# A change to a kernel

A Trainium2 kernel in Tile. Each change is traced through the code before it is run; then its result is given, and at the end why.

## The inputs

From the reference program:

~~~python
D_MODEL = 1024
BATCH = 1
SEQ = 512
DEPTH = 1
CONV_CH = D_MODEL // 2
CONV_WIDTH = 31
N_HEADS = 8
HEAD_DIM = 64
ATTN_WIDTH = N_HEADS * HEAD_DIM
D_FF = ((8 * D_MODEL // 3 + 255) // 256) * 256
Q_BLOCK = 128
EPS = 1e-6
COL_SIZES = (2 * CONV_CH,
             ATTN_WIDTH,
             ATTN_WIDTH,
             ATTN_WIDTH,
             N_HEADS,
             D_MODEL,
             D_MODEL)
IN_COLS = sum(COL_SIZES)
COL_SPLITS = tuple(int(s) for s in np.cumsum(COL_SIZES)[:-1])
kernel_name = "hybrid_conformer_conv_fox_attention_swiglu"
_drawn_inputs = setup_inputs
def setup_inputs(seed: int = 0) -> dict:
    key = jax.random.key(seed)
    ks = jax.random.split(key, 20)
    f32 = jnp.float32
    def nrm(k, shape, fan_in):
        return jax.random.normal(k, shape, f32) * fan_in ** -0.5
    def gain(k, shape):
        return 1.0 + 0.02 * jax.random.normal(k, shape, f32)
    return {
        "x": jax.random.normal(ks[0], (BATCH, SEQ, D_MODEL), f32),
        "g_mix": gain(ks[1], (DEPTH, D_MODEL)),
        "w_in": nrm(ks[2], (DEPTH, D_MODEL, IN_COLS), D_MODEL),
        "b_forget": jax.random.uniform(ks[3], (DEPTH, N_HEADS), f32, 2.0, 5.0),
        "w_dw": nrm(ks[4], (DEPTH, CONV_WIDTH, CONV_CH), CONV_WIDTH),
        "b_dw": 0.02 * jax.random.normal(ks[5], (DEPTH, CONV_CH), f32),
        "g_conv_ln": gain(ks[6], (DEPTH, CONV_CH)),
        "b_conv_ln": 0.02 * jax.random.normal(ks[7], (DEPTH, CONV_CH), f32),
        "w_conv_out": nrm(ks[8], (DEPTH, CONV_CH, D_MODEL), CONV_CH),
        "g_q": gain(ks[9], (DEPTH, HEAD_DIM)),
        "g_k": gain(ks[10], (DEPTH, HEAD_DIM)),
        "w_attn_out": nrm(ks[11], (DEPTH, ATTN_WIDTH, D_MODEL), ATTN_WIDTH),
        "w_out": nrm(ks[12], (DEPTH, D_MODEL, D_MODEL), D_MODEL),
        "g_ffn": gain(ks[13], (DEPTH, D_MODEL)),
        "w_ffn_in": nrm(ks[14], (DEPTH, D_MODEL, 2 * D_FF), D_MODEL),
        "w_ffn_out": nrm(ks[15], (DEPTH, D_FF, D_MODEL), D_FF),
    }
def setup_inputs(seed=0):
    import zlib
    import numpy as np
    out = dict(_drawn_inputs(seed))
    spreads = {}
    factors = {'g_mix': 5.522,
     'b_dw': 10.492,
     'g_conv_ln': 20.209,
     'b_conv_ln': 48.698,
     'g_q': 8.0,
     'g_k': 8.0,
     'g_ffn': 10.351}
    for name, (base, spread) in spreads.items():
        noise = np.random.default_rng([zlib.crc32(name.encode()), seed]).standard_normal(out[name].shape)
        drawn = base * np.exp(spread * noise) if base else spread * noise
        out[name] = __import__('jax').numpy.asarray(drawn.astype(out[name].dtype))
    for name, factor in factors.items():
        out[name] = (out[name] * factor).astype(out[name].dtype)
    return out
~~~

## The kernel

This version passes the check below. Parts that the changes do not touch are left out, as marked.

~~~python
from contextlib import ExitStack, contextmanager
import concourse.bass as bass
import concourse.tile as tile
from concourse import mybir
from concourse._compat import with_exitstack
from concourse.masks import make_causal_mask, make_identity, make_upper_triangular
F32 = mybir.dt.float32
F32R = mybir.dt.float32r
BF16 = mybir.dt.bfloat16
AF = mybir.ActivationFunctionType
ALU = mybir.AluOpType
AX = mybir.AxisListType
P = 128
S = 512
NT = S // P
D = 1024
KT = D // P
CC = 512
NJ = CC // P
CW = 31
H = 8
HD = 64
AW = H * HD
DFF = 2816
NF = DFF // P
EPS = 1e-6
NEG = -1e30
A1, A2, Q0, K0, V0, GA0, GB0 = 0, 512, 1024, 1536, 2048, 2568, 3592
@with_exitstack
def hybrid_layer(ctx, tc, x, g_mix, w_in, b_forget, w_dw, b_dw, g_ln, b_ln, w_conv_out,
                 g_q, g_k, w_attn_out, w_out, g_ffn, w_ffn_in, w_ffn_out, out):
    nc = tc.nc
    A, G = nc.scalar, nc.gpsimd
# ... lines 34 to 44 stand in the diff
    def mx(n=512):
        return ps.tile([P, n], F32, tag="mx", name="mx")
# ... lines 47 to 53 stand in the diff
        return big.tile([P, 512], dt, tag="wk", bufs=4, name=name)
    def split(hi, lo, src):
        A.copy(hi, src)
        V.tensor_tensor(lo, src, hi.bitcast(F32), op=ALU.subtract)
    class Line:
        now = 0
        threads = []
        pe = ve = 0.0
        margin = 1000
        filler = None
        @classmethod
        def pe_adds(cls, ns):
            cls.pe += ns
            while cls.filler and cls.ve <= cls.pe - cls.margin:
                ve = cls.ve
                if next(cls.filler, True):
                    cls.filler = None
                cls.ve += min(ve - cls.pe, 0)
        @classmethod
        def ve_adds(cls, ns):
            cls.ve = max(cls.ve, cls.pe) + ns
        @classmethod
        def spawn(cls, gen, delay=0, order=0):
            th = [cls.now + delay, gen, order]
            cls.threads.append(th)
            return th
        @classmethod
        def step(cls, th):
            try:
                th[0] = cls.now + next(th[1])
            except StopIteration:
                cls.threads.remove(th)
# ... lines 86 to 92 left out
        def join(cls, *ths):
            for th in ths:
                while th in cls.threads:
                    cls.pe = max(cls.pe, cls.ve)
                    cls.step(th)
# ... lines 98 to 109 left out
    def v_adds(name, n, args):
        if name in ("tensor_reduce", "bn_stats"):
            n = 512
        Line.ve_adds((66 + n * (8 if name == "reciprocal" else 1)) / 0.96 + 20)
    def t_adds(name, n, args):
        if name == "transpose":
            Line.pe_adds(56 if args[0].dtype == F32R else 107)
        else:
            Line.pe_adds(max(n / 2.4, 107) if args[0].dtype == F32R else n / 0.6)
    V, T = Clocked(nc.vector, v_adds), Clocked(nc.tensor, t_adds)
    plan = []
    def add_group(w, kt, nk, c0, n, pair=None):
        first = len(plan)
        for k0 in range(0, kt, nk):
            plan.append(dict(w=w, k0=k0, nk=nk, c0=c0, n=n, pair=pair))
        return range(first, len(plan))
    ga1 = [add_group(w_in, KT, 4, A1 + j * P, P, A2 + j * P) for j in range(2)]
    ga2 = add_group(w_in, KT, 2, A1 + 256, 256, A2 + 256)
    gq = add_group(w_in, KT, 2, Q0, 512)
    gk = add_group(w_in, KT, 2, K0, 512)
    gv = [add_group(w_in, KT, 4, V0 + 256, 256 + H), add_group(w_in, KT, 4, V0, 256)]
    order_g = ((1, 0), (1, 1), (0, 0), (0, 1))
    gg = [add_group(w_in, KT, 2, (GA0, GB0)[wh] + g * 512, 512) for wh, g in order_g]
# ... lines 133 to 155 stand in the diff
            load(len(ready))
            raw = loaded[len(ready)]
            loaded[len(ready)] = None
# ... lines 159 to 165 stand in the diff
        load(i + 2 + RAW)
        d = plan[i]
        return ready[i][0], ready[i][1], d["k0"], d["nk"]
    def mm3(o, l_hi, l_lo, r_hi, r_lo, first, last):
        T.matmul(o, l_hi, r_hi, start=first, stop=False)
        T.matmul(o, l_hi, r_lo, start=False, stop=False)
        T.matmul(o, l_lo, r_hi, start=False, stop=last)
    def t_block(o, ch, col, r_of, k_end, passes=(0, 1, 2), by_k=True):
        hi, lo, k0, nk = ch
        if by_k and passes == (0, 1, 2):
            order = [(kk, p) for kk in range(nk) for p in passes]
        else:
            order = [(kk, p) for p in passes for kk in range(nk)]
        for kk, p in order:
            T.matmul(o, (hi, hi, lo)[p][:, kk, col:col + P], r_of(k0 + kk)[p == 1],
                     start=k0 + kk == 0 and p == 0, stop=k0 + kk == k_end and p == 2)
    def t_group(group, cols, r_of, done, before=None):
        bank = [acc() for _ in cols]
        k_end = plan[group[-1]]["k0"] + plan[group[-1]]["nk"] - 1
        for i in group:
            ch = chunk(i)
            if before:
                before(i)
            for s, col in enumerate(cols):
                t_block(bank[s], ch, col, r_of, k_end)
                if i == group[-1]:
                    done(s, bank)
                Line.tick()
    def n_group(group, l_of, done, tail=1, accs=acc):
        n = plan[group[0]]["n"]
        bank = [accs(n) for _ in range(NT)]
        k_end = plan[group[-1]]["k0"] + plan[group[-1]]["nk"] - 1
        def one(ch, t):
            hi, lo, k0, nk = ch
            for kk in range(nk):
                l_hi, l_lo = l_of(k0 + kk, t)
                mm3(bank[t], l_hi, l_lo, hi[:, kk, :], lo[:, kk, :], k0 + kk == 0, k0 + kk == k_end)
        body, last = group[:len(group) - tail], group[len(group) - tail:]
        for i in body:
            ch = chunk(i)
            for t in range(NT):
                one(ch, t)
                Line.tick()
        prepare(last[0] + 2)
        load(last[0] + 2 + RAW)
        chs = [ready[i] + (plan[i]["k0"], plan[i]["nk"]) for i in last]
        todo = [(t, ch) for t in range(NT) for ch in chs]
        for t, ch in todo:
            one(ch, t)
            if t == NT - 1 and (tail == 1 or ch is not chs[-1]):
                prepare(last[0] + 3 + [c is ch for c in chs].index(True))
            if ch is chs[-1]:
# ... lines 218 to 239 stand in the diff
        for c in (0, 512):
            nc.sync.dma_start(xt[t][:, c:c + 512], x[t * P:(t + 1) * P, c:c + 512])
    load_x(0)
    load_x(1)
    load(1)
    load_x(2)
# ... lines 246 to 253 stand in the diff
        return power(ms, n)
    def power(ms, n=1):
        r = sm.tile([P, n], F32, tag=f"rs{n}", bufs=4 if n == 1 else 2, name="rs")
        G.tensor_tensor(r, ms, nhalf[:, :n], op=ALU.pow)
        return r
    def half(tl, c):
        return tl[:, c * 512:c * 512 + 512]
    def mean_sq(dst, tl, c):
        junk = wk(BF16, name="junk")
        A.activation(junk, half(tl, c), AF.Square, scale=D ** -0.5, accum_out=dst[:, c:c + 1])
    def rstd2(ms2):
        ms = sm.tile([P, 1], F32, tag="ms1", name="ms")
        V.scalar_tensor_tensor(ms, ms2[:, 0:1], EPS, ms2[:, 1:2], op0=ALU.add, op1=ALU.add)
        return power(ms)
    def x_stats(t):
        ms2 = sm.tile([P, 2], F32, tag="ms2", name="ms2")
        for c in range(2):
            mean_sq(ms2, xt[t], c)
        return rstd2(ms2)
    def transpose4(src):
        pt = mx()
        for k in range(4):
            T.transpose(pt[:, k * P:(k + 1) * P], src[:, k * P:(k + 1) * P], ident)
        return pt
    def to_hT(t, c, pt, hi, lo):
        split(hi[:, c * 4:c * 4 + 4, t * P:(t + 1) * P], lo[:, c * 4:c * 4 + 4, t * P:(t + 1) * P],
              pt.rearrange("p (k c) -> p k c", c=P))
    def x_scale(t, c, inv):
        V.scalar_tensor_tensor(half(xt[t], c), half(xt[t], c), inv, g_ps[c], op0=ALU.mult, op1=ALU.mult)
# ... lines 283 to 289 left out
    def conv_in(j, p1, p2, c0=0, n=S):
# ... lines 291 to 296 left out
    def first_pairs(groups, r_hi, r_lo, late, done, early=None):
        (a0, a1), (b0, b1) = groups
        def ahead(i):
            prepare(i)
            load(i + RAW)
        ahead(a0)
        banks = {}
        for i, hf in ((a0, 0), (a1, 0), (b0, 0), (a0, 1), (a1, 1), (b0, 1), (b1, 0), (b1, 1)):
            if i in (a0, b0):
                banks[i, hf] = [(mx if (i, hf) == (b0, 1) else acc)(256) for _ in range(2)]
            bank = banks[i - plan[i]["k0"] // 4, hf]
            cs = slice(hf * 256, hf * 256 + 256)
            r_of = lambda k: (r_hi[:, k, cs], r_lo[:, k, cs])
            if (i, hf) == (a0, 1):
                late()
            passes = (0, 1, 2)
            ahead(i)
            ch = ready[i] + (plan[i]["k0"], plan[i]["nk"])
            if (i, hf) == (a0, 0):
                passes = (1, 2)
                for s in range(2):
                    t_block(bank[s], ch, s * P, r_of, KT - 1, (0,))
                if early:
                    early()
            if (i, hf) == (a1, 0):
                ahead(b0)
            for s in range(2):
                t_block(bank[s], ch, s * P, r_of, KT - 1, passes, by_k=hf == 1)
                if s and hf and i < b1:
                    ahead(b1 + (a0, a1, b0).index(i))
                if s and i in (a1, b1):
                    done(i == b1, bank, hf * 256, 256)
                Line.tick()
    inv = [x_stats(0), None, None, None]
    x_scale(0, 0, inv[0])
    pt0 = [transpose4(half(xt[0], 0))]
    inv[1] = x_stats(1)
    x_scale(0, 1, inv[0])
    x_scale(1, 0, inv[1])
    pt0.append(transpose4(half(xt[0], 1)))
    x_scale(1, 1, inv[1])
    to_hT(0, 0, pt0[0], hT_hi, hT_lo)
    pt1 = transpose4(half(xt[1], 0))
    prepare(0)
    to_hT(1, 0, pt1, hT_hi, hT_lo)
    to_hT(0, 1, pt0[1], hT_hi, hT_lo)
    def x_second():
        pt = transpose4(half(xt[1], 1))
        prepare(1)
        ms2 = sm.tile([P, 2], F32, tag="ms2", name="ms2")
        mean_sq(ms2, xt[2], 0)
        to_hT(1, 1, pt, hT_hi, hT_lo)
        mean_sq(ms2, xt[2], 1)
        inv[2] = rstd2(ms2)
        inv[3] = x_stats(3)
# ... lines 352 to 376 stand in the diff
    for j in range(NJ):
        T.transpose(pp[:, j * 34:(j + 1) * 34], prm_n[:, j * P:(j + 1) * P], ident[:34, :34])
    V.tensor_copy(prm.rearrange("p j c -> p (j c)"), pp[:, :NJ * 34])
    A.copy(trir, tri)
    V.tensor_tensor(gqk[:, 0, :], gqk[:, 0, :], gqk[:, 1, :], op=ALU.mult)
    V.tensor_scalar(gqk[:, 0, :], gqk[:, 0, :], HD ** -0.5, None, op0=ALU.mult)
    cv = [slot(name=f"cv{j}") for j in range(NJ)]
    def conv():
        for js in ((0, 1), (2, 3)):
            for tap in range(CW):
                for j in js:
                    yield False
                    if tap == 0:
                        V.tensor_scalar(cv[j][:, :S], apad[j][:, 0:S], prm[:, j, 0:1], prm[:, j, CW:CW + 1],
                                        op0=ALU.mult, op1=ALU.add)
                    else:
                        V.scalar_tensor_tensor(cv[j][:, :S], apad[j][:, tap:tap + S], prm[:, j, tap:tap + 1],
                                               cv[j][:, :S], op0=ALU.mult, op1=ALU.add)
    Line.filler = conv()
    def conv_done(s, bank):
        if s % 2:
            conv_in(2 + s // 2, bank[s - 1], bank[s])
    t_group(ga2, [0, 256, 128, 384], h_r, conv_done)
    def qk_done(dst):
        def done(t, b):
            A.copy(dst[:, t, :], b)
        return done
    def qk_norm(dst, gain):
        ssh = sm.tile([P, NT * H], F32, tag="ssh", bufs=2, name="ssh")
        for t in range(NT):
            sq = wk(name="sq")
            A.activation(sq, dst[:, t, :], AF.Square)
            yield 1
            V.tensor_reduce(ssh[:, t * H:(t + 1) * H], sq.rearrange("p (h d) -> p h d", d=HD), axis=AX.X, op=ALU.add)
        inv = rstd(ssh, 1.0 / HD, NT * H)
        yield 8
        for t in range(NT):
            d3 = dst[:, t, :].rearrange("p (h d) -> p h d", d=HD)
            V.tensor_tensor(d3, d3, inv[:, t * H:(t + 1) * H].unsqueeze(2).to_broadcast([P, H, HD]), op=ALU.mult)
            if gain is not None:
                yield 1
                G.tensor_tensor(d3, d3, gain.unsqueeze(1).to_broadcast([P, H, HD]), op=ALU.mult)
            yield 1
    qn, kn = g8(name="qn"), g8(name="kn")
    n_group(gq, h_l, qk_done(qn))
    qn_th = Line.spawn(qk_norm(qn, gqk[:, 0, :]))
    n_group(gk, h_l, qk_done(kn))
# ... lines 424 to 430 stand in the diff
            n = 256 + H * g
            A.copy(raw[:, :n], b[:, :n])
            if g == 1:
                V.tensor_tensor(fz[:, t, :], raw[:, 256:256 + H], bf, op=ALU.add)
            src = raw[:, :256].rearrange("p (q b d) -> p q b d", b=2, d=HD)
            for odd in range(2):
                A.copy(v4(t, g)[:, :, odd, odd, :], src[:, :, odd, :])
            for odd in range(2):
# ... lines 439 to 446 stand in the diff
        az, e, t1, t2, sr, lf, pre, c_n = (part(scr, i) for i in range(8))
        V.tensor_scalar(az, fz, -1.0, None, op0=ALU.mult)
        V.tensor_tensor(az, az, fz, op=ALU.max)
        A.activation(e, az, AF.Exp, scale=-1.0)
        yield 2
        V.tensor_scalar(az, fz, 0.0, None, op0=ALU.min)
        V.tensor_scalar(t1, e, 2.0, None, op0=ALU.add)
        V.reciprocal(t1, t1)
        V.tensor_tensor(t1, t1, e, op=ALU.mult)
        V.tensor_tensor(t2, t1, t1, op=ALU.mult)
        V.tensor_scalar(sr, t2, 1.0 / 15, None, op0=ALU.mult)
        for n in (13, 11, 9, 7, 5, 3):
            V.scalar_tensor_tensor(sr, sr, 1.0 / n, t2, op0=ALU.add, op1=ALU.mult)
        V.scalar_tensor_tensor(sr, sr, 1.0, t1, op0=ALU.add, op1=ALU.mult)
        V.scalar_tensor_tensor(lf, sr, -2.0, az, op0=ALU.mult, op1=ALU.add)
        V.memset(pre[:, 0, :], 0.0)
        for t in range(1, NT):
            V.tensor_tensor(pre[:, t, :], pre[:, t - 1, :], lf[:, t - 1, :], op=ALU.add)
        lf_hi, lf_lo, pr_hi, pr_lo = (part(scr_r, i) for i in range(4))
        split(lf_hi, lf_lo, lf)
        split(pr_hi, pr_lo, pre)
        yield 4
        co = mx()[:, :NT * H]
        fl2 = lambda a_: a_.rearrange("p t h -> p (t h)")
        T.matmul(co, trir, fl2(lf_hi), start=True, stop=False)
        T.matmul(co, trir, fl2(lf_lo), start=False, stop=False)
        T.matmul(co, onesr, fl2(pr_hi), start=False, stop=False)
        T.matmul(co, onesr, fl2(pr_lo), start=False, stop=True)
        V.tensor_copy(c_n, co.rearrange("p (t h) -> p t h", h=H))
        split(c_q[:, :, :, 0], c_q[:, :, :, 1], c_n)
        V.tensor_scalar(c_k, c_q.bitcast(F32), -1.0, None, op0=ALU.mult)
    n_group(gv[0], h_l, v_done(1))
    fg_th = Line.spawn(forget())
# ... lines 480 to 487 stand in the diff
        sk_t.append(b_)
    OT = [None] * 4
    def h_split(h):
        hs = slice(h * HD, (h + 1) * HD)
        sq, sk = sq_t[h % 2], sk_t[h % 2]
        A.copy(sk[:, :, 64:128], kn[:, :, hs])
        A.copy(sq[:, :, 0:64], qn[:, :, hs])
        A.copy(sq[:, :, 64:128], sq[:, :, 0:64].bitcast(F32))
        G.tensor_tensor(sk[:, :, 0:64], kn[:, :, hs], sk[:, :, 64:128].bitcast(F32), op=ALU.subtract)
        G.tensor_tensor(sq[:, :, 128:192], qn[:, :, hs], sq[:, :, 0:64].bitcast(F32), op=ALU.subtract)
    def h_aug(h):
        G.tensor_copy(sq_t[h % 2][:, :, 192:194], c_q[:, :, h, :].bitcast(F32))
        G.tensor_copy(sk_t[h % 2][:, :, 130:132], c_k[:, :, h, :].bitcast(F32))
    def h_tr(src, c0, n, copy):
        pt = mx()
        for t in range(NT):
            T.transpose(pt[:n, t * P:(t + 1) * P].bitcast(F32R), src[:, t, c0:c0 + n], identr)
        o = slot(F32R, "qkt")
        copy(o[:n, :S], pt[:n, :])
        return o
    where = {0: (0, 0), 1: (1, 0), 2: (2, 0), 3: (2, 256)}
    def h_scores(ops):
        k1, q1, k2, q2 = ops
        banks = {3: mx(), 2: mx(), 1: mx()}
        banks[0] = banks[2]
# ... lines 513 to 539 left out
    def h_probsT(probs):
        banks = {}
        for b_, kbs in ((2, (2, 3)), (1, (1,)), (0, (0,))):
            pt = mx()
# ... lines 544 to 548 left out
            hi, lo = slot(F32R, "pth")[:, :n], slot(F32R, "ptl")[:, :n]
# ... lines 550 to 552 left out
    def h_out(h, banks):
        pv = mx()
        todo = [(kb, 0) for kb in range(NT)] + [(kb, 1) for kb in reversed(range(NT))]
        for kb, w in todo:
            b_, o = where[kb]
            part_ = banks[b_][w]
            n = S - kb * P
            first, last = (kb, w) == todo[0], (kb, w) == todo[-1]
# ... lines 561 to 571 left out
    def h_operands(h):
        sq, sk = sq_t[h % 2], sk_t[h % 2]
# ... lines 574 to 582 left out
    def attention():
        while any(th in Line.threads for th in (qn_th, kn_th, fg_th)):
# ... lines 585 to 591 left out
        for h in range(H):
# ... lines 593 to 598 left out
            banks = h_probsT(probs)
# ... lines 600 to 605 left out
    for (wh, g), grp in zip(order_g, gg):
# ... lines 607 to 615 left out
    def conv_norm():
        lnt = []
        def normalise(t):
            pt, mv, r = lnt[t]
# ... lines 620 to 622 left out
        for t in range(NT):
            pt = mx()
# ... lines 625 to 627 left out
            V.bn_stats(st, pt)
            mv = sm.tile([P, 2], F32, tag="mv", name="mv")
            V.bn_aggr(mv, st)
            lnt.append((pt, mv, rstd(mv[:, 1:2], 1.0)))
            if t:
                normalise(t - 1)
            yield 1
        normalise(NT - 1)
        yield 3
        for j in range(NJ):
            pt = mx()
            for t in range(NT):
                T.transpose(pt[:, t * P:(t + 1) * P], lnt[t][:, j * P:(j + 1) * P], ident)
            A.activation(cv[j][:, :S], pt, AF.Silu, bias=prm[:, j, CW + 2:CW + 3], scale=prm[:, j, CW + 1:CW + 2])
            hi, lo = slot(F32R, "aThi"), slot(F32R, "aTlo")
            split(hi[:, :S], lo[:, :S], cv[j][:, :S])
            aT.append((hi, lo))
            yield 1
    while Line.filler and not next(Line.filler, True):
        pass
    Line.filler = None
    sig_th = Line.spawn(gate_sigmoid(1))
    def ya_done(g):
# ... lines 651 to 657 stand in the diff
        V.tensor_tensor(lo[:, :S], gate[0, g][:, s, :], hi[:, :S].bitcast(F32), op=ALU.subtract)
    def yc_done(g):
        def done(s, bank):
            V.tensor_tensor(gate[0, g][:, s, :], bank[s], gate[0, g][:, s, :], op=ALU.mult)
# ... lines 662 to 668 stand in the diff
    cols4 = [0, 128, 256, 384]
    ln_th = Line.spawn(conv_norm())
    for g in range(2):
        t_group(gya[g], cols4, ot_r, ya_done(g), before=lambda i: Line.join(att_th) if i == gya[0][1] else None)
    Line.join(sig_th, ln_th)
    row = gain_row(g_ffn, G)
    Line.spawn(gate_sigmoid(0))
    for g in range(2):
        t_group(gyc[g], cols4, at_r, yc_done(g))
    x1 = []
    for t in range(NT):
        xx = x4(name=f"x1_{t}")
        G.dma_start(xx, x[t * P:(t + 1) * P, :])
# ... lines 682 to 699 stand in the diff
            mean_sq(ms2[t], x1[t], c)
            if c == 0 and t == 2:
                Line.spawn(gain2(), 4)
            if c == 1:
                norm_th[t] = Line.spawn(norm2(t), 1, order=-t)
        return done
    def gain2():
        for b_ in gain_bcast(row, mx):
            g_bc2.append(slot(name="gffn")[:, :S])
            A.copy(g_bc2[-1], b_)
# ... lines 710 to 754 stand in the diff
def kernel(**inputs):
    import numpy as _np
    import concourse.bacc as _bacc
    from concourse.bass_utils import run_bass_kernel_spmd as _run
    nc = _bacc.Bacc("TRN2", target_bir_lowering=False, num_devices=1)
    arrays, args = {}, []
    for name in _INS:
        a = _np.ascontiguousarray(inputs[name])
        arrays[f"in_{name}_dram"] = a
        args.append(nc.dram_tensor(f"in_{name}_dram", a.shape, mybir.dt.from_np(a.dtype), kind="ExternalInput").ap())
    for i, (shape, dtype) in enumerate(_OUTS):
        dt = mybir.dt.from_np(_np.dtype(dtype))
        args.append(nc.dram_tensor(f"out_{i}_dram", shape, dt, kind="ExternalOutput").ap())
    with tile.TileContext(nc) as tc:
        hybrid_layer(tc, *args)
    r = _run(nc, [arrays], core_ids=[0])
    return r.results[0]["out_0_dram"]
~~~

## The check

Each version is built for the chip and then run in the instruction-level simulator with its race detector on. The run must end, and the outputs must be finite and agree with the reference within bounds. A version can fail by a data race, a semaphore race, a deadlock, NaN or inf, wrong values, a read of memory that it has not written, or a refusal by the build. The simulator fills memory that was never written with NaN and refuses most reads of bytes that still belong to an earlier tile. Tile gives a tile its slot at its first write; tiles of one tag take their slots in the order in which the code first writes them, while other ready work may be reordered; a deadlock over slots is found when the kernel is built.

## Change 1, to the kernel above

~~~diff
--- before.py
+++ after.py
@@ -34,11 +34,12 @@
     x, out = x[0], out[0]
     w_in, w_conv_out, w_attn_out = w_in[0], w_conv_out[0], w_attn_out[0]
     w_out, w_ffn_in, w_ffn_out = w_out[0], w_ffn_in[0], w_ffn_out[0]
-    const = ctx.enter_context(tc.tile_pool(name="const", bufs=1))
+    keep = ctx.enter_context(tc.tile_pool(name="keep", bufs=1))
     wp = ctx.enter_context(tc.tile_pool(name="wp", bufs=2))
     big = ctx.enter_context(tc.tile_pool(name="big", bufs=1))
     sm = ctx.enter_context(tc.tile_pool(name="sm", bufs=4))
     ps = ctx.enter_context(tc.tile_pool(name="ps", bufs=4, space=bass.MemoryType.PSUM))
+    side = tc.alloc_tile_pool(name="side", bufs=1, side="right", reuse_waits="tile")
     ctx.enter_context(tc.manual_schedule())
     def acc(n=512):
         return ps.tile([P, n], F32, tag="acc", name="acc")
@@ -47,7 +48,7 @@
     def slot(dt=F32, name="s2"):
         return big.tile([P, 542], dt, tag="s2", bufs=26, name=name)
     def g8(dt=F32, name="g8"):
-        return big.tile([P, 4, 512], dt, tag="g8", bufs=5, name=name)
+        return side.tile([P, 4, 512], dt, tag="g8", bufs=5, name=name)
     def x4(dt=F32, name="x4"):
         return big.tile([P, D], dt, tag="x4", bufs=4, name=name)
     def wk(dt=F32, name="wk"):
@@ -133,23 +134,22 @@
     gya = [add_group(w_attn_out, 4, 2, g * 512, 512) for g in range(2)]
     gyc = [add_group(w_conv_out, 4, 2, g * 512, 512) for g in range(2)]
     go = [add_group(w_out, KT, 2, c * 512, 512) for c in range(2)]
-    gf1 = [add_group(w_ffn_in, KT, 4, f * P, P, DFF + f * P) for f in range(2)]
-    gf2 = [add_group(w_ffn_in, KT, 2, f * P, 256, DFF + f * P) for f in range(2, NF, 2)]
-    gd = [add_group(w_ffn_out, NF, 2, h * 512, 512) for h in range(2)]
     RAW = 3
-    on_pool = [*range(gq[0], gg[0][0]), *range(gg[1][0], gg[-1][-1] + 1)]
-    on_pool += gf1[0]
+    by_dma = range(ga2[0], len(plan))
     loaded, ready = [], []
+    def halves(d):
+        return [(0, d["c0"])] + ([(d["n"], d["pair"])] if d["pair"] is not None else [])
+    def w_rows(d, c0):
+        rows = d["w"][d["k0"] * P:(d["k0"] + d["nk"]) * P, :].rearrange("(k p) c -> p k c", p=P)
+        return rows[:, :, c0:c0 + d["n"]]
     def load(i):
         while len(loaded) <= min(i, len(plan) - 1):
             d = plan[len(loaded)]
             n = d["n"]
             cols = n * (1 if d["pair"] is None else 2)
             raw = wp.tile([P, d["nk"], cols], F32, tag="raw", bufs=RAW, name="wraw")
-            rows = d["w"][d["k0"] * P:(d["k0"] + d["nk"]) * P, :].rearrange("(k p) c -> p k c", p=P)
-            nc.sync.dma_start(raw[:, :, :n], rows[:, :, d["c0"]:d["c0"] + n])
-            if d["pair"] is not None:
-                nc.sync.dma_start(raw[:, :, n:], rows[:, :, d["pair"]:d["pair"] + n])
+            for at, c0 in halves(d):
+                nc.sync.dma_start(raw[:, :, at:at + n], w_rows(d, c0))
             loaded.append(raw)
     def prepare(i):
         while len(ready) <= min(i, len(plan) - 1):
@@ -159,7 +159,13 @@
             hi = wp.tile(list(raw.shape), F32R, tag="whi", bufs=3, name="whi")
             lo = wp.tile(list(raw.shape), F32R, tag="wlo", bufs=3, name="wlo")
             A.copy(hi, raw)
-            (G if len(ready) in on_pool else V).tensor_tensor(lo, raw, hi.bitcast(F32), op=ALU.subtract)
+            if len(ready) in by_dma:
+                d = plan[len(ready)]
+                A.activation(lo, raw, AF.Copy, scale=-1.0)
+                for at, c0 in halves(d):
+                    G.dma_start(lo[:, :, at:at + d["n"]], w_rows(d, c0), accum_op=ALU.add)
+            else:
+                V.tensor_tensor(lo, raw, hi.bitcast(F32), op=ALU.subtract)
             ready.append((hi, lo))
     def chunk(i):
         prepare(i + 2)
@@ -218,22 +224,23 @@
                 done(t, bank[t])
             Line.tick()
     def gain_row(g, queue):
-        row = g8(name="grow")[0:1, 0:2, :]
-        queue.dma_start(row.rearrange("p a c -> p (a c)"), g)
-        return row
+        rows = [slot(name="grow")[0:1, :512] for _ in range(2)]
+        for c, r_ in enumerate(rows):
+            queue.dma_start(r_, g[:, c * 512:(c + 1) * 512])
+        return rows
     def gain_bcast(row, bank):
         res = []
         for c in range(2):
             b_ = bank()
-            T.matmul(b_, onesr.bitcast(F32)[0:1, :], row[:, c, :], start=True, stop=True)
+            T.matmul(b_, onesr.bitcast(F32)[0:1, :], row[c], start=True, stop=True)
             res.append(b_)
         return res
     row = gain_row(g_mix, nc.sync)
-    onesr = const.tile([P, P], F32R, name="onesr")
+    onesr = keep.tile([P, P], F32R, name="onesr")
     V.memset(onesr.bitcast(F32), 1.0)
-    ident = const.tile([P, P], F32, name="ident")
+    ident = keep.tile([P, P], F32, name="ident")
     make_identity(nc, ident)
-    nhalf = const.tile([P, 32], F32, name="nhalf")
+    nhalf = keep.tile([P, 32], F32, name="nhalf")
     V.memset(nhalf, -0.5)
     xt = [x4(name=f"x{t}") for t in range(NT)]
     def load_x(t):
@@ -246,8 +253,8 @@
     load_x(3)
     load(2)
     g_ps = gain_bcast(row, acc)
-    hT_hi = big.tile([P, KT, S], F32R, tag="hThi", name="hT_hi")
-    hT_lo = big.tile([P, KT, S], F32R, tag="hTlo", name="hT_lo")
+    hT_hi = side.tile([P, KT, S], F32R, name="hT_hi")
+    hT_lo = side.tile([P, KT, S], F32R, name="hT_lo")
     def rstd(ss, scale, n=1):
         ms = sm.tile([P, n], F32, tag=f"ms{n}", bufs=4 if n == 1 else 2, name="ms")
         V.tensor_scalar(ms, ss, scale, EPS, op0=ALU.mult, op1=ALU.add)
@@ -352,25 +359,25 @@
     x_th = [Line.spawn(x_rest(t), t - 2) for t in (2, 3)]
     first_pairs(ga1[:2], hT_hi, hT_lo, lambda: Line.join(*x_th),
                 lambda j, bank, c0, n: conv_in(j, bank[0], bank[1], c0, n), x_second)
-    identr = const.tile([P, P], F32R, name="identr")
+    identr = side.tile([P, P], F32R, name="identr")
     A.copy(identr, ident)
     prm_n = big.tile([34, CC], F32, tag="wk", bufs=4, name="prm_n")
     G.dma_start(prm_n[:CW, :], w_dw[0])
     G.dma_start(prm_n[CW:CW + 1, :], b_dw)
     G.dma_start(prm_n[CW + 1:CW + 2, :], g_ln)
     G.dma_start(prm_n[CW + 2:CW + 3, :], b_ln)
-    gqk = const.tile([P, 2, HD], F32, name="gqk")
+    gqk = side.tile([P, 2, HD], F32, name="gqk")
     G.dma_start(gqk[:, 0, :], g_q.broadcast_to([P, HD]))
     G.dma_start(gqk[:, 1, :], g_k.broadcast_to([P, HD]))
-    bf = const.tile([P, H], F32, name="bf")
+    bf = side.tile([P, H], F32, name="bf")
     G.dma_start(bf, b_forget.broadcast_to([P, H]))
     tri = big.tile([P, P], F32, tag="wk", bufs=4, name="tri")
     make_upper_triangular(nc, tri, 1.0, diag=True)
-    mask = const.tile([P, S], F32, name="mask")
+    mask = side.tile([P, S], F32, name="mask")
     G.memset(mask, 0.0)
     make_causal_mask(nc, mask[:, 384:512], NEG)
-    trir = const.tile([P, P], F32R, name="trir")
-    prm = const.tile([P, NJ, 34], F32, name="prm")
+    trir = side.tile([P, P], F32R, name="trir")
+    prm = side.tile([P, NJ, 34], F32, name="prm")
     h_r = lambda k: (hT_hi[:, k, :], hT_lo[:, k, :])
     h_l = lambda k, t: (hT_hi[:, k, t * P:(t + 1) * P], hT_lo[:, k, t * P:(t + 1) * P])
     pp = mx()
@@ -424,7 +431,7 @@
     kn_th = Line.spawn(qk_norm(kn, None))
     vv = [[slot(F32R, "vv") for _ in range(2)] for _ in range(NT)]
     v4 = lambda t, g: vv[t][g][:, :512].rearrange("p (q b s d) -> p q b s d", b=2, s=2, d=HD)
-    fz = const.tile([P, NT, H], F32, name="fz")
+    fz = side.tile([P, NT, H], F32, name="fz")
     def v_done(g):
         def done(t, b):
             raw = wk(name="v")
@@ -439,8 +446,8 @@
                 G.tensor_tensor(v4(t, g)[:, :, odd, 1 - odd, :], src[:, :, odd, :],
                                 v4(t, g)[:, :, odd, odd, :].bitcast(F32), op=ALU.subtract)
         return done
-    c_q = const.tile([P, NT, H, 2], F32R, name="c_q")
-    c_k = const.tile([P, NT, H, 2], F32R, name="c_k")
+    c_q = side.tile([P, NT, H, 2], F32R, name="c_q")
+    c_k = side.tile([P, NT, H, 2], F32R, name="c_k")
     def forget():
         scr, scr_r = wk(name="scr"), wk(F32R, name="scr_r")
         part = lambda tl, i: tl[:, i * NT * H:(i + 1) * NT * H].rearrange("p (t h) -> p t h", h=H)
@@ -480,8 +487,8 @@
     n_group(gv[1], h_l, v_done(0))
     sq_t, sk_t = [], []
     for i in range(2):
-        a_ = const.tile([P, NT, 196], F32R, name=f"sq{i}")
-        b_ = const.tile([P, NT, 132], F32R, name=f"sk{i}")
+        a_ = side.tile([P, NT, 196], F32R, name=f"sq{i}")
+        b_ = side.tile([P, NT, 132], F32R, name=f"sk{i}")
         G.memset(a_.bitcast(F32)[:, :, 194:196], 1.0)
         G.memset(b_.bitcast(F32)[:, :, 128:130], 1.0)
         sq_t.append(a_)
@@ -651,7 +658,7 @@
         def done(s, bank):
             V.tensor_tensor(gate[1, g][:, s, :], bank[s], gate[1, g][:, s, :], op=ALU.mult)
         return done
-    merged = []
+    merged, m_ths = [], []
     def m_split(g, s, hi, lo):
         A.copy(hi[:, :S], gate[0, g][:, s, :])
         yield 1 + g
@@ -662,7 +669,7 @@
             (V if g else G).tensor_tensor(gate[0, g][:, s, :], gate[0, g][:, s, :], gate[1, g][:, s, :], op=ALU.add)
             hi, lo = slot(F32R, "mhi"), slot(F32R, "mlo")
             merged.append((hi, lo))
-            Line.spawn(m_split(g, s, hi, lo), 1 - g)
+            m_ths.append(Line.spawn(m_split(g, s, hi, lo), 1 - g))
         return done
     ot_r = lambda k: (OT[k][:, 0, :], OT[k][:, 1, :])
     at_r = lambda k: (aT[k][0][:, :S], aT[k][1][:, :S])
@@ -682,18 +689,7 @@
         x1.append(xx)
     g_bc2 = []
     ms2 = [sm.tile([P, 2], F32, tag="ms2", name="ms2") for _ in range(NT)]
-    h2_hi = big.tile([P, KT, S], F32R, tag="hThi", name="h2_hi")
-    h2_lo = big.tile([P, KT, S], F32R, tag="hTlo", name="h2_lo")
     norm_th = [None] * NT
-    def norm2(t):
-        inv = rstd2(ms2[t])
-        yield 1
-        hh = [wk(name="h2"), wk(name="h2")]
-        for c in range(2):
-            V.scalar_tensor_tensor(hh[c], half(x1[t], c), inv, g_bc2[c], op0=ALU.mult, op1=ALU.mult)
-        for c in range(2):
-            yield 2
-            to_hT(t, c, transpose4(hh[c]), h2_hi, h2_lo)
     def o_done(c):
         def done(t, b):
             V.tensor_tensor(half(x1[t], c), half(x1[t], c), b, op=ALU.add)
@@ -710,45 +706,271 @@
         yield 0
     m_l = lambda k, t: (merged[k][0][:, t * P:(t + 1) * P], merged[k][1][:, t * P:(t + 1) * P])
     n_group(go[0], m_l, o_done(0), accs=mx)
+    Line.join(*m_ths)
+    side.release()
+    side = tc.alloc_tile_pool(name="ffn", bufs=1, side="right", reuse_waits="tile")
+    KH = KT // 2
+    NP = NF // 2
+    def f4(dt=F32, name="f4"):
+        return side.tile([P, KH, 256], dt, tag="f4", bufs=22, name=name)
+    op_n = [0]
+    def wp4(dt=F32R, name="wo"):
+        tag = ("raw", "whi", "wlo")[op_n[0] % 3]
+        op_n[0] += 1
+        return wp.tile([P, KH, 256], dt, tag=tag, bufs=3, name=name)
+    def w_quarter(m, u, c):
+        c0 = u * DFF + m * 256
+        return w_ffn_in[c * 512:(c + 1) * 512, c0:c0 + 256].rearrange("(k p) c -> p k c", p=P)
+    WHERE = {"A11": (0, 0), "A12": (0, 1), "A21": (1, 0), "A22": (1, 1)}
+    wq = {}
+    def f_load(m, key):
+        if m >= NP:
+            return
+        wq[m, key] = t = (wp4 if (m, key) == (1, "A21") else f4)(F32, "w" + key)
+        nc.sync.dma_start(t, w_quarter(m, *WHERE["A21" if key == "S1" else key]))
+        if key == "S1":
+            G.dma_start(t, w_quarter(m, 1, 1), accum_op=ALU.add)
+    def f_sum(m, key):
+        a, b, = {"S2": ("S1", "A11"), "S3": ("A11", "A21"), "S4": ("A12", "A11")}[key]
+        o = {"S2": "A11", "S3": "A21", "S4": "A12"}[key]
+        V.tensor_tensor(wq[m, o], wq[m, a], wq[m, b], op=ALU.subtract)
+    SRC = {1: "A11", 2: "A12", 3: "A12", 4: "A22", 5: "S1", 6: "A11", 7: "A21"}
+    ops_ = {}
+    def w_neg(m, p, alloc=wp4):
+        lo = alloc(F32R, "wl")
+        ops_[m, p] = [None, lo]
+        A.activation(lo, wq[m, SRC[p]], AF.Copy, scale=-1.0)
+        G.dma_start(lo, w_quarter(m, *WHERE[SRC[p]]), accum_op=ALU.add)
+    def w_hi(m, p, alloc=wp4):
+        src = wq[m, SRC[p]]
+        if p == 4:
+            hi = src.bitcast(F32R)
+        else:
+            hi = alloc(F32R, "wh")
+        A.copy(hi, src)
+        if p in (1, 2, 4):
+            ops_[m, p][0] = hi
+        else:
+            ops_[m, p] = [hi, src.bitcast(F32R)]
+    def w_lo(m, p):
+        hi, lo = ops_[m, p]
+        V.tensor_tensor(lo, lo.bitcast(F32), hi.bitcast(F32), op=ALU.subtract)
+    seq = [(0, 1), (0, 2), (1, 1), (1, 2),
+           (0, 5), (0, 6), (1, 5), (0, 7), (1, 6), (0, 4), (1, 7), (0, 3), (2, 1), (1, 4), (2, 2), (1, 3)]
+    for m in range(2, NP):
+        seq += [s_ for s_ in ((m, 5), (m, 6), (m + 1, 1), (m, 7), (m + 1, 2), (m, 4), (m, 3)) if s_[0] < NP]
+    at = {s_: n for n, s_ in enumerate(seq)}
+    NS = len(seq)
+    todo = [[] for _ in range(NS)]
+    def plan_for(m, p, lead, fn, *args):
+        if (m, p) in at:
+            todo[max(at[m, p] - lead, 0)].append((fn, args))
+    B11, B21, B22, T1, T2, T3, T4 = range(7)
+    B_OF = {1: B11, 2: B21, 3: B22, 4: T4, 5: T1, 6: T2, 7: T3}
+    bop = {}
+    def b_op(q):
+        if q not in bop:
+            bop[q] = f4(F32R, "bh"), f4(F32R, "bl")
+        return bop[q]
+    for key in ("A11", "A12", "S1", "A21", "A22"):
+        f_load(0, key)
+        if key[:2] == "A1":
+            f_load(1, key)
+    def k4(t):
+        return t[:, :S].rearrange("p (k c) -> p k c", c=P)
+    h_raw = {}
+    def norm2(t):
+        inv = rstd2(ms2[t])
+        yield 1
+        hh = [wk(name="h2"), wk(name="h2")]
+        th, pos = divmod(t, 2)
+        cs = slice(pos * P, pos * P + P)
+        def scale(c):
+            V.scalar_tensor_tensor(hh[c], half(x1[t], c), inv, g_bc2[c], op0=ALU.mult, op1=ALU.mult)
+        def turn(c):
+            pt = transpose4(hh[c])
+            h_raw[t, c] = k4(slot(name="hr"))
+            A.copy(h_raw[t, c], k4(pt))
+        def t_split(q, src):
+            split(b_op(q)[0][:, :, cs], b_op(q)[1][:, :, cs], src)
+        def sub(o, a, b):
+            V.tensor_tensor(o, a, b, op=ALU.subtract)
+        scale(0)
+        scale(1)
+        if th == 0:
+            for c, q in ((0, B11), (1, B21)):
+                yield 2
+                turn(c)
+                t_split(q, h_raw[t, c])
+            return
+        yield 1000
+        turn(0)
+        t1 = h_raw[t - 2, 0]
+        sub(t1, h_raw[t, 0], t1)
+        t_split(T1, t1)
+        yield 1000
+        turn(1)
+        yield 1000
+        b22 = h_raw[t, 1]
+        t2, t3, t4 = k4(slot(name="t2")), h_raw[t, 0], h_raw[t - 2, 1]
+        sub(t2, b22, t1)
+        t_split(T2, t2)
+        yield 1000
+        sub(t3, b22, t3)
+        t_split(T3, t3)
+        yield 1000
+        sub(t4, t4, t2)
+        t_split(T4, t4)
+        yield 1000
+        t_split(B22, b22)
+    act = [None] * NF
+    X, Y, Z = {}, {}, {}
+    def product(m, p):
+        hi, lo = ops_.pop((m, p))
+        bh, bl = bop[B_OF[p]]
+        new = p in (1, 2, 5)
+        if p == 1:
+            X[m] = acc()
+        elif p == 2:
+            Z[m] = mx()
+        elif p == 5:
+            Y[m] = mx()
+        o = Z[m] if p == 2 else Y[m] if p in (3, 5) else X[m]
+        for f in range(2):
+            fs = slice(f * P, f * P + P)
+            for w in range(3):
+                for k in range(KH):
+                    first = new and f + w + k == 0
+                    T.matmul(o[:, f * 256:f * 256 + 256], (hi, hi, lo)[w][:, k, fs], (bh, bl, bh)[w][:, k, :],
+                             start=first, stop=w == 2 and k == KH - 1, skip_group_check=not (new and f == 0))
+    c11, c12, c22 = {}, {}, {}
+    def combine(m, p):
+        if p == 1:
+            c11[m] = wk(name="c11")
+            A.copy(c11[m], X[m])
+        elif p == 2:
+            V.tensor_tensor(c11[m], Z[m], c11[m], op=ALU.add)
+            A.activation(c11[m], c11[m], AF.Silu)
+        elif p == 6:
+            c12[m] = wk(name="c12")
+            A.copy(c12[m], X[m])
+        elif p == 7:
+            c22[m] = slot(name="c22")[:, :S]
+            A.copy(c22[m], X[m])
+            V.tensor_tensor(c22[m], Y[m], c22[m], op=ALU.add)
+        elif p == 4:
+            for i in range(2):
+                act[2 * m + i] = slot(name="act")[:, :S]
+                hs = slice(i * 256, i * 256 + 256)
+                V.tensor_tensor(act[2 * m + i][:, :256], c11[m][:, hs], X[m][:, hs], op=ALU.mult)
+        elif p == 3:
+            V.tensor_tensor(c12[m], Y[m], c12[m], op=ALU.add)
+            A.activation(c12[m], c12[m], AF.Silu)
+            for i in range(2):
+                hs = slice(i * 256, i * 256 + 256)
+                V.tensor_tensor(act[2 * m + i][:, 256:], c12[m][:, hs], c22[m][:, hs], op=ALU.mult)
+    def prep_first():
+        yield 0
+        w_neg(0, 1), w_hi(0, 1)
+        yield 2
+        w_neg(0, 2, f4), w_hi(0, 2, f4)
+        yield 2
+        w_neg(1, 1, f4), w_hi(1, 1, f4)
+        f_sum(0, "S3")
+        yield 2
+        f_sum(0, "S2")
+        w_neg(1, 2, f4), w_hi(1, 2, f4)
+        yield 1
+        f_sum(0, "S4")
+        w_hi(0, 5), w_lo(0, 5)
+        yield 1
+        f_load(1, "S1")
+    def one(n):
+        product(*seq[n])
+        combine(*seq[n])
+    down, acts = {}, {}
+    def d_rows(k):
+        return w_ffn_out[k * P:(k + 1) * P, :]
+    def down_load(k):
+        if k < NF:
+            raw = wp.tile([P, D], F32, tag="raw", bufs=3, name="wd")
+            nc.sync.dma_start(raw, d_rows(k))
+            down[k] = raw
+    def down_split(k):
+        if k < NF:
+            raw = down[k]
+            hi = wp.tile([P, D], F32R, tag="whi", bufs=3, name="wdh")
+            lo = wp.tile([P, D], F32R, tag="wlo", bufs=3, name="wdl")
+            A.activation(lo, raw, AF.Copy, scale=-1.0)
+            G.dma_start(lo, d_rows(k), accum_op=ALU.add)
+            A.copy(hi, raw)
+            down[k] = hi, lo
+    def act_split(k):
+        if k < NF:
+            hi, lo = f4(F32R, "ah"), f4(F32R, "al")
+            hi, lo = (t.rearrange("p k c -> p (k c)")[:, :S] for t in (hi, lo))
+            split(hi, lo, act[k])
+            acts[k] = hi, lo
+    for m in range(NP):
+        if m > 1:
+            for p in (1, 2):
+                plan_for(m, p, 5, w_neg, m, p)
+                plan_for(m, p, 3, w_hi, m, p)
+        plan_for(m, 4, 5, w_neg, m, 4)
+        plan_for(m, 4, 3, w_hi, m, 4)
+        if m > 0:
+            plan_for(m, 5, 4, f_sum, m, "S3")
+            plan_for(m, 5, 3, f_sum, m, "S2")
+            plan_for(m, 5, 3, f_sum, m, "S4")
+        for p in (5, 6, 7, 3):
+            if (m, p) != (0, 5):
+                plan_for(m, p, 3, w_hi, m, p)
+                plan_for(m, p, 3, w_lo, m, p)
+    after = {(0, 1): (1, "A21")}
+    for m in range(NP):
+        after[m, 5] = (m + 1, "A21" if m else "A22")
+        after[m, 6] = (m + 2, "A11") if m + 2 < NP else (m + 1, "A22")
+        after[m, 7] = (m + 2, "A12")
+        if 0 < m < NP - 2:
+            after[m, 4] = (m + 1, "A22")
+        after[m, 3] = (m + 2, "S1")
+    first_th = Line.spawn(prep_first(), 1)
     n_group(go[1], m_l, o_done(1), tail=3)
-    act = []
-    cur = []
-    def act_slots(f):
-        if f < 12:
-            hi, lo = slot(F32R, "acth"), slot(F32R, "actl")
-            return hi[:, :S], lo[:, :S]
-        if f % 2 == 0:
-            a_ = g8(F32R, "act8")
-            cur[:] = [a_]
-            return a_[:, 0, :], a_[:, 1, :]
-        return cur[0][:, 2, :], cur[0][:, 3, :]
-    def swiglu(f, pg, pu, c0=0, n=512):
-        if c0 == 0:
-            act.append(act_slots(f))
-        hi, lo = act[f]
-        sl = wk(name="sl")
-        A.activation(sl[:, :n], pg, AF.Silu)
-        V.tensor_tensor(sl[:, :n], sl[:, :n], pu, op=ALU.mult)
-        split(hi[:, c0:c0 + n], lo[:, c0:c0 + n], sl[:, :n])
-    prepare(gf1[0][-1])
-    Line.join(norm_th[0], norm_th[1])
-    first_pairs(gf1, h2_hi, h2_lo, lambda: Line.join(norm_th[2], norm_th[3]),
-                lambda f, bank, c0, n: swiglu(f, bank[0], bank[1], c0, n))
-    h2_r = lambda k: (h2_hi[:, k, :], h2_lo[:, k, :])
-    for gi, grp in enumerate(gf2):
-        def done(s, bank):
-            if s % 2:
-                swiglu(2 + 2 * gi + s // 2, bank[s - 1], bank[s])
-        t_group(grp, [0, 256, 128, 384], h2_r, done)
-    act_l = lambda k, t: (act[k][0][:, t * P:(t + 1) * P], act[k][1][:, t * P:(t + 1) * P])
-    def f_done(hf):
-        def done(t, b):
-            cs = slice(hf * 512, (hf + 1) * 512)
-            V.tensor_tensor(x1[t][:, cs], x1[t][:, cs], b, op=ALU.add)
-            nc.sync.dma_start(out[t * P:(t + 1) * P, cs], x1[t][:, cs])
-        return done
-    for hf in range(2):
-        n_group(gd[hf], act_l, f_done(hf), accs=acc if hf == 0 else mx)
+    Line.join(first_th, norm_th[0], norm_th[1])
+    n2, n3 = (lambda: Line.step(norm_th[2])), (lambda: Line.step(norm_th[3]))
+    tokens = {0: (n2,), 1: (n2,), 2: (n3, n3, n2), 3: (n3, n2), 4: (n3, n2), 5: (n3, n2), 6: (n3,)}
+    for n in range(NS):
+        for th in tokens.get(n, ()):
+            if th is n2 and norm_th[2] in Line.threads or th is n3 and norm_th[3] in Line.threads:
+                th()
+        for fn, args in todo[n]:
+            fn(*args)
+        one(n)
+        if seq[n] in after:
+            f_load(*after[seq[n]])
+        if n >= NS - 4:
+            i = n - NS + 4
+            if i < 3:
+                down_load(i)
+            if i > 0:
+                down_split(i - 1)
+            if i > 1:
+                act_split(i - 2)
+    banks = [(acc, acc, mx, mx)[i % 4]() for i in range(8)]
+    for k in range(NF):
+        down_load(k + 3)
+        if k > 0:
+            down_split(k + 2)
+        act_split(k + 2)
+        hi, lo = down[k]
+        for i in range(8):
+            t, c = divmod(i, 2)
+            ts, cs = slice(t * P, (t + 1) * P), slice(c * 512, (c + 1) * 512)
+            mm3(banks[i], acts[k][0][:, ts], acts[k][1][:, ts], hi[:, cs], lo[:, cs], k == 0, k == NF - 1)
+            if k == NF - 1:
+                V.tensor_tensor(x1[t][:, cs], x1[t][:, cs], banks[i], op=ALU.add)
+                nc.sync.dma_start(out[t * P:(t + 1) * P, cs], x1[t][:, cs])
+    side.release()
 _INS = ["x", "g_mix", "w_in", "b_forget", "w_dw", "b_dw", "g_conv_ln", "b_conv_ln", "w_conv_out",
         "g_q", "g_k", "w_attn_out", "w_out", "g_ffn", "w_ffn_in", "w_ffn_out"]
 _OUTS = [((1, 512, 1024), "float32")]
~~~

### Trace

1. Hunks in order.
- Pools: `const` becomes `keep`. A right-hand pool `side` takes g8, hT, identr, gqk, bf, mask, trir, prm, fz, c_q, c_k, sq and sk.
- Plan: gf1, gf2 and gd go. `go[1]` becomes the last group.
- `prepare`: for chunks from `ga2[0]` on, lo is written as -raw, then an accumulating DMA adds w.
- `gain_row`: two `s2` slots instead of one g8.
- `m_ths` collects the m_split threads.
- Tail: `side` is released, pool `ffn` opens with tag `f4` (22 bufs), and `wp4` takes tiles from the wp tags `raw`, `whi`, `wlo` (3 bufs each). A seven-product Winograd scheme replaces FFN-in, and a new loop does FFN-out on eight banks.

2. Does `lo = -raw` plus w give the low part? hi and lo are F32R tiles, so `A.activation(lo, raw, AF.Copy, scale=-1.0)` stores the rounded -w, and the add of w leaves w - hi. The destination is float32r, so the DMA both casts and accumulates. The Trainium skill's DMA page ties both of those to GpSimd issue, and `G.dma_start` is on that queue. It also warns that an accumulate must not meet another access of the same bytes; the order activation, DMA, matmul is a tracked dependency through tile `lo`.

3. Does anything use `side` after `side.release()`? onesr, ident and nhalf are in `keep`, and those are what gain2, transpose4 and power use. merged are `s2` slots in `big`. m_split reads gate, a g8-shaped tile, and `Line.join(*m_ths)` stands before the release. The printed lines show no later reader.

4. Algebra. S3 = A11-A21 is made before S2 = S1-A11 overwrites A11, and S4 = A12-S2 follows. T1 = B12-B11, T2 = B22-T1, T3 = B22-B12, and `sub(t4, t4, t2)` gives B21-T2, the negative of the usual T4, so X + P4 is the right sign. X holds P1, P1+P6, +P7, +P4; Y holds P5, +P3. The formulas are right.

5. PSUM flags in `product`. For a new bank, only f=w=k=0 has start, which clears the bits of the whole bank × quadrants, as the Trainium skill's PSUM page states. The f=1 half, columns 256 to 511, then overwrites on its first write and accumulates afterwards. Reads between products leave the bits alone. No fault.

6. Tag `f4`, 22 slots. Before the loop: seven loads, six operands of (0,2), (1,1), (1,2), one S1 of m=1, four of B11/B21, which makes 18. T1 and T2 make 22. T3 (n=3) takes the pair freed by product (0,2) at n=1, T4 the pair of (1,1), A22 of m=1 and B22 hi the pair of (1,2), B22 lo the S1 of m=0 freed at n=4. After (0,6) the load A11 of m=2 takes A11 of m=0. Each later load follows the product that frees one slot. This tag closes.

7. Tags `raw`, `whi`, `wlo` around `go[1]`. Call its four chunks c0 to c3 (KT=8, nk=2). `go[0]` ends with `prepare(last[0] + 3 + 0)`, which is c2. So c0, c1, c2 hold all three `whi` slots when `go[1]` starts. `chunk(c0)` calls `prepare(i + 2)`, again c2. c3 has no hi yet.

8. `n_group(go[1], m_l, o_done(1), tail=3)`: body = [c0], last = [c1, c2, c3]. The body runs t=0..3 with `Line.tick()` after each, four ticks. Only after that does `prepare(last[0] + 2)` write the hi of c3. The tail then runs t outermost: (0,c1), (0,c2), (0,c3), (1,c1), and so on to (3,c3). All three chunks must be live together, which takes all three `whi` slots, c3 taking the one that c0 gives back.

9. Can something else take that slot first? `first_th = Line.spawn(prep_first(), 1)` stands just before this call. prep_first starts with `yield 0`, then `w_neg(0, 1), w_hi(0, 1)`. The body of `tick` is left out, but spawn sets `cls.now + delay` and step sets `cls.now + next(...)`. If tick advances by one and then steps those due, the first tick runs `yield 0`, and the pair runs in that tick or the second. If it advances after stepping, it is the third; with a strict comparison as well, the fourth. All of these lie inside the body's four ticks, before c3 is prepared.

10. Which tags do they take? op_n is 0 at `w_neg(0, 1)`, since the first loads use f4 and the only load by wp4, (1,"A21"), comes after product (0,1). So the lo takes `raw`. Raw slots free once a chunk is split, so that is harmless. `w_hi(0, 1)` has p=1, so it calls `alloc(F32R, "wh")` with op_n=1: tag `whi`.

11. So the first writes of `whi` run c0, c1, c2, hi(0,1), c3. hi(0,1) takes the slot of c0. It is last read by product (0,1), after all of `go[1]`. c3 must take the slot of c1 or c2. Their last readers are the t=3 matmuls of the tail, which stand on the TensorE queue behind (0,c3). (0,c3) reads the hi of c3. Under `tc.manual_schedule()` the matmuls of one engine keep program order, so (0,c3) waits for the copy into c3's hi, the copy waits for c1's release, and that release waits for matmuls behind (0,c3). This is a cycle over slots.

12. Could the order be changed to escape it? Tiles of one tag are first written in code order, so c3 cannot go ahead of hi(0,1). A fourth buffer does not exist: `bufs=3` in both `prepare` and wp4. `wlo` is not hit first: prep_first reaches op_n=2 only at `w_hi(0, 5)`, many ticks later.

13. A further place: norm2 for t=3 is spawned in the last done of `go[1]`, with one tick left. It has eight segments; at most one runs there, and the tokens give six steps. Under the likely tick the last one, `t_split(B22, b22)`, is never emitted for t=3, and product (0,3) would read columns 128 to 255 of B22 unwritten. This depends on the same hidden tick and would be met only in the run.

14. Weighing: the slot cycle on `whi` between hi(0,1) and c3 is met while the kernel is built, ahead of any read of B22. It holds for each plausible form of the hidden tick. The forecast is a deadlock found by the build.

Verdict before the run: it deadlocks (chance of passing: 8 in 100).

### Result

The version deadlocked.

~~~text
DeadlockException: Deadlock detected!
Tile whi_3557 (needed by I-3559, InstTensorCopy from kernel.py::161) is waiting for a slot of tag 'whi' (without tag= or offset=, a tile's tag is its name) of pool 'wp' (bufs=3); all of that tag's slots are held by wh_3524, whi_3446, whi_3484.
If the tiles on a line above must be live at the same time, raise bufs= for their tag or give some of them another tag.
  line 990, in kernel: with tile.TileContext(nc) as tc:
~~~

## Trying a fix

Steps 7 to 12 found this fault: `whi_3557`, needed by I-3559, is the last chunk's hi; `wh_3524` is hi(0,1), and `whi_3446` and `whi_3484` are likely c1 and c2, filling bufs=3. By the same count hi(0,5) overfills `wlo`. Step 13's missing token is mended too.

~~~diff
--- before.py
+++ after.py
@@ -872,5 +872,5 @@
     def prep_first():
         yield 0
-        w_neg(0, 1), w_hi(0, 1)
+        w_neg(0, 1)
         yield 2
         w_neg(0, 2, f4), w_hi(0, 2, f4)
@@ -879,7 +879,8 @@
         f_sum(0, "S3")
         yield 2
+        w_neg(1, 2, f4), w_hi(1, 2, f4)
+        yield 1000
+        w_hi(0, 1)
         f_sum(0, "S2")
-        w_neg(1, 2, f4), w_hi(1, 2, f4)
-        yield 1
         f_sum(0, "S4")
         w_hi(0, 5), w_lo(0, 5)
@@ -939,5 +940,5 @@
     Line.join(first_th, norm_th[0], norm_th[1])
     n2, n3 = (lambda: Line.step(norm_th[2])), (lambda: Line.step(norm_th[3]))
-    tokens = {0: (n2,), 1: (n2,), 2: (n3, n3, n2), 3: (n3, n2), 4: (n3, n2), 5: (n3, n2), 6: (n3,)}
+    tokens = {0: (n2,), 1: (n2,), 2: (n3, n3, n2), 3: (n3, n2), 4: (n3, n2), 5: (n3, n2), 6: (n3,), 7: (n3,)}
     for n in range(NS):
         for th in tokens.get(n, ()):
~~~

The parked part of `prep_first` runs in `Line.join`, after every matmul of `go[1]` is written, so both operands find free `whi` and `wlo` slots. hi(0,1) still reads A11 before S2 overwrites it, and the rotation of `op_n` is unchanged. The guarded token at 7 finishes B22 before product (0,3) at 11. The main risk is lo(1,4): it waits for a `raw` slot until product (0,4), a forward wait that appears free of a cycle. A pass is likely. Chance of passing: 77 in 100.

The patched version was refused by the build.

~~~text
DOES NOT COMPILE: [INTERNAL_ERROR] [NCC_INLA001] Unhandled exception with message: === BIR verification failed ===
Reason: Instruction output is consumed by FP32r matmult I-3927 but is not rounded to FP32r
Instruction: I-3505
Opcode: DMACopy
Instruction Source: (DMACopy: I-3505)Source Kernel "kernel:"File "kernel.py",line 730
Output index: 0
Argument AP:
Access Pattern: [[1024,128],[256,4],[1,256]]
Offset: 0
Memory Location: {wS1_3504}@SB<0,212960>(128x4096)#Internal DebugInfo: <wS1_3504||[128, 4, 256]>
[cut]
~~~

### A second try, on top of the first

The slot deadlock is gone, and a fault that it hid now shows. The build refuses I-3505, a DMA at line 730, `nc.sync.dma_start(t, w_quarter(...))`, which writes plain F32 into `wS1_3504`; the FP32r matmul I-3927, likely in product (0,5), consumes it. In `w_hi`, `src.bitcast(F32R)` makes that loaded tile the low operand. `w_lo` rounds it later, but in place, and the check still names the DMA. The rest of the message is cut. A11, A12 and A21 are reused so for p=6, 3 and 7, and A22 as hi for p=4. Separate rounded tiles from `f4` would need another `f4` slot, and the loads keep all 22 occupied. Reading these reused operands as F32 in `product` covers all five places without another slot.

~~~diff
--- before.py
+++ after.py
@@ -842,5 +842,8 @@
                 for k in range(KH):
                     first = new and f + w + k == 0
-                    T.matmul(o[:, f * 256:f * 256 + 256], (hi, hi, lo)[w][:, k, fs], (bh, bl, bh)[w][:, k, :],
+                    l_, r_ = (hi, hi, lo)[w][:, k, fs], (bh, bl, bh)[w][:, k, :]
+                    if p > 2 and (w == 2) != (p == 4):
+                        l_, r_ = l_.bitcast(F32), r_.bitcast(F32)
+                    T.matmul(o[:, f * 256:f * 256 + 256], l_, r_,
                              start=first, stop=w == 2 and k == KH - 1, skip_group_check=not (new and f == 0))
     c11, c12, c22 = {}, {}, {}
~~~

No FP32r matmul reads a quarter tile any more: for p=3, 5, 6 and 7 only the low pass becomes F32, and for p=4 only the two high passes. Both operands change together, and the values, slots and start flags stay as they were. The remaining risk is a fault never yet reached in a run, such as a race between loads and accumulates. A pass is likely. Chance of passing: 77 in 100.

The patched version passed the check.

The run confirms that the build accepts the patched version and that its outputs pass; it was not run on a chip. The patch cures the deadlock and the refusal. By the code the reused tiles are rounded in place before their matmuls, so the second patch meets the build's check and is not shown to mend a wrong value. It gives up writing the parked part of `prep_first` inside `go[1]`, and FP32r in 6 of the 21 passes of each `m`. No run tested the added token alone. The claim on `wlo` rests on the left-out `tick`; by the printed yields `hi(0,5)` would follow the last chunk's lo, so it would wait for c1's release. "keep all 22 occupied" is too strong: no load follows (0,4).

## Why change 1 failed

The deciding rule of the deadlock comes from the message, the check's text and the code: three buffers for a tag, first writes in code order, and a tail that keeps three chunks live. Before the change `prepare` alone wrote `whi`, one chunk after another.

The second rule is the build's: a tile that an FP32r matmul reads must not have a plain F32 DMA from a kernel input among its writers, even where a later instruction rounds it in place. That the in-place rounding does not satisfy the check is borne out by the refusal. Before the change no matmul read a raw weight tile; hi and lo were F32R tiles of their own.

On a chip. The build stops while the instructions are being ordered, so no program exists and nothing reaches a chip.

The trace in hindsight. The forecast was right, and by the real cause. Step 11 decided it; the message's three holders confirm it and settle that hi(0,1) comes before the last chunk, which in step 9 rested on the left-out `tick`. No step looked at what the build asks of an FP32r operand, which was the next fault.

Step 6 is false in "Each later load follows the product that frees one slot": `(1, "A21")` comes from `wp4`, so product (1,7) frees no `f4` slot for its load of `(3, "A12")`. The slot freed by (0,4) covers it, and the count of 22 still holds.

Step 3's "g8-shaped tile" rests on left-out lines.

Step 13's doubt was never run by itself: the patched version adds a seventh token for `norm2(3)`, so no run shows what six would have done.

To carry over. When work spawned beside a matmul group takes a tile of the tag from which that group still has to prepare a chunk, list the tag's first writes in code order and find each holder's last reader: a long-lived tile between them can make the chunk wait on matmuls queued behind its own use. When a loaded tile is reused as an FP32r operand, check each of its writers, not the last alone.
